# A change to a kernel

A Trainium2 kernel in raw Bass. Each change is traced through the code before it is run; then its result is given, and at the end why.

## The inputs

From the reference program:

~~~python
D_MODEL = 1024
BATCH = 1
SEQ = 512
DEPTH = 2
CHUNK = 64
N_MIXERS = 2
N_SSD_LAYERS = (DEPTH + 1) // 2
N_SWA_LAYERS = DEPTH // 2
EPS = 1e-6
D_FF = 4 * D_MODEL
SSD_HEAD_DIM = 64
SSD_INNER = (3 * D_MODEL) // 2
SSD_HEADS = SSD_INNER // SSD_HEAD_DIM
SSD_GROUPS = 4
SSD_STATE = 128
SSD_CONV = 4
SSD_GN = SSD_GROUPS * SSD_STATE
SSD_CONV_DIM = SSD_INNER + 2 * SSD_GN
SSD_IN = SSD_INNER + SSD_CONV_DIM + SSD_HEADS
SWA_HEAD_DIM = 64
SWA_Q_HEADS = D_MODEL // SWA_HEAD_DIM
SWA_KV_HEADS = 4
SWA_WINDOW = 128
SWA_WINDOW_CHUNKS = SWA_WINDOW // CHUNK
SWA_Q_WIDTH = SWA_Q_HEADS * SWA_HEAD_DIM
SWA_KV_WIDTH = SWA_KV_HEADS * SWA_HEAD_DIM
SWA_IN = SWA_Q_WIDTH + 2 * SWA_KV_WIDTH
MEM_TOKENS = 256
MEM_HEADS = 4
MEM_HEAD_DIM = 128
MEM_WIDTH = MEM_HEADS * MEM_HEAD_DIM
REL_BUCKETS = 32
REL_MAX_DIST = 128
kernel_name = "hybrid_ssd_swa_sink_memxattn_trunk"
~~~

The reference program's inputs, by name, type and shape:

~~~text
x: float32 [1, 512, 1024]
mem: float32 [1, 256, 1024]
ssd_w_in: float32 [1, 1024, 4632]
ssd_conv_w: float32 [1, 4, 2560]
ssd_conv_b: float32 [1, 2560]
ssd_dt_bias: float32 [1, 24]
ssd_A_log: float32 [1, 24]
ssd_D: float32 [1, 24]
ssd_gate_norm: float32 [1, 1536]
ssd_w_out: float32 [1, 2048, 1024]
swa_w_in: float32 [1, 1024, 2048]
swa_sinks: float32 [1, 16]
swa_w_out: float32 [1, 1536, 1024]
rel_bias: float32 [32, 16]
mem_norm: float32 [2, 1024]
w_mem_kv: float32 [2, 1024, 1024]
norm_mix_pre: float32 [2, 1024]
norm_mix_post: float32 [2, 1024]
norm_mlp_pre: float32 [2, 1024]
norm_mlp_post: float32 [2, 1024]
w_up: float32 [2, 1024, 4096]
w_down: float32 [2, 4096, 1024]
~~~

## The kernel

This version passes the check below. Parts that the changes do not touch are left out, as marked.

~~~python
import math
from contextlib import ExitStack
import numpy as np
import concourse.bass as bass
from concourse import mybir
F32 = mybir.dt.float32
F32R = mybir.dt.float32r
ALU = mybir.AluOpType
ACT = mybir.ActivationFunctionType
AX = mybir.AxisListType
P = 128
T, D, FF, M = 512, 1024, 4096, 256
KT, NT, MT = D // P, T // P, M // P
EPS = 1e-6
HD, SH, SG, SR = 64, 24, 4, 6
# ... lines 16 to 19 left out
QH, KVH, CH = 16, 4, 64
NCH = T // CH
MH = 4
NBUCKET, REL = 32, 192
LOOK = 3
B_MEM, N_MEM = 0, 0
B_Z, N_Z, G_Z = 4, 4, 3
B_X, N_X, G_X = 7, 7, 5
B_Q0, N_Q0 = 12, 12
# ... lines 29 to 36 stand in the diff
ARENA = 211968
POOL = 83968
R_RAW, R_ABS, R_E, R_1E, R_LN, R_E1, R_T, R_Q, R_DT, R_DA, R_CS, R_AFT, R_TOT, R_A = range(14)
U0 = [0, 16, 24, 32, 40]
S0 = [0, 8, 16, 24, 32]
def bucket_onehot():
# ... lines 43 to 48 left out
def build(nc, a, out):
    ctx = ExitStack()
    with ctx:
        def sem(name):
            return ctx.enter_context(nc.semaphore(name))
        base = (nc.sbuf_base + 31) // 32 * 32
        ctx.enter_context(nc.sbuf_tensor("arena", [P, ARENA // 4], F32))
        pool = base + POOL
        at = [base]
        def put(name, shape, dt=F32, off=None):
            size = int(np.prod(shape[1:])) * 4
            where = at[0] if off is None else pool + int(off * 1024)
            assert where + size <= base + ARENA, name
            if off is None:
                at[0] += (size + 31) // 32 * 32
            return nc.alloc_sbuf_tensor_at(name, shape, dt, offset=where)
# ... lines 65 to 68 left out
        kv_at = at[0]
        memKT = [put(f"memKT{i}", [P, MH, M]) for i in range(2)]
        memV = [put(f"memV{i}", [P, MT, MH * P]) for i in range(2)]
        ident = put("ident", [P, P])
        upper = put("upper", [P, P])
        after = put("after", [P, P])
# ... lines 75 to 77 left out
        small_at = at[0]
        small = put("small", [P, 14, NT * SH])
        msum = put("msum", [P, 4, 16])
# ... lines 81 to 105 left out
        qmT0 = put("qmT0", [P, MH, T], F32, 64)
# ... lines 107 to 112 left out
        ymhi0 = put("ymhi0", [P, MH, T], F32R, 72)
        ymlo0 = put("ymlo0", [P, MH, T], F32R, 80)
# ... lines 115 to 125 left out
        mp0 = [put(f"mp0{i}", [P, 2, M], F32, 88 + 2 * i) for i in range(2)]
        mpT0 = [put(f"mpT0{i}", [P, MT, T], F32, 94 + 4 * i) for i in range(2)]
# ... lines 128 to 133 left out
        rstd = put("rstd", [P, T], F32, 88)
        sqsum = put("sqsum", [P, T], F32, 90)
        hidhi = put("hidhi", [P, 4, 4, T], F32R, 24)
        hidlo = put("hidlo", [P, 4, 4, T], F32R, 56)
        kT = put("kT", [CH, KVH, T], F32, 0)
        V = put("V", [P, NT, KVH * CH], F32, 8)
        V2 = put("V2", [P, NT, KVH * CH], F32, 12)
        qmT1 = put("qmT1", [P, MH, T], F32, 16)
# ... lines 142 to 152 stand in the diff
        o_tok = put("o_tok", [P, NT, D], F32, 24)
        g_mem, g_mix_pre, g_mix_post, g_mlp_pre, g_mlp_post = (
            [par[:, 16 * j + 8 * i:16 * j + 8 * i + 8] for i in range(2)] for j in range(5))
        g_gate = par[:, 80:92]
        conv_w = par[:, 92:172].rearrange("p (w j b) -> p w j b", w=TAPS, b=4)
        conv_b = par[:, 172:192].rearrange("p (j b) -> p j b", b=4)
        G = [ctx.enter_context(nc.psum_tensor(f"G{i}", [P, 512], F32)) for i in range(4)]
        X = [ctx.enter_context(nc.psum_tensor(f"X{i}", [P, 512], F32)) for i in range(4)]
        Ybank, Obank, Sbank = [X[2], G[1]], [X[3], G[2]], G[0]
# ... lines 162 to 165 left out
        bank_free = [sem(f"bank_free{i}") for i in range(4)]
# ... lines 167 to 198 left out
        ma_s, ma_neg, ma_exp, ma_p, ma_tr, ma_pT, ma_o, ma_hi, ma_lo = (
            sem(n) for n in ("ma_s", "ma_neg", "ma_exp", "ma_p", "ma_tr", "ma_pT", "ma_o", "ma_hi", "ma_lo"))
        hidsq_done, hhi_done, hid_done = sem("hidsq_done"), sem("hhi_done"), sem("hid_done")
        v2_done = sem("v2_done")
        a_s, a_sb, a_neg, a_exp, a_p, a_tr, a_pT, a_o, a_hi, a_lo = (
# ... lines 204 to 207 left out
        def group_ready(eng, n, p_end, b):
            if b < 3:
                eng.wait_ge(out_ready, 3 * n + b + 1)
            else:
                eng.wait_ge(panel_done, p_end)
        block = ctx.enter_context(nc.Block())
        @block.sync
        def _(sp):
            def load(src, blk, q):
                if not (isinstance(blk, int) and 4 * blk + q < 2):
                    sp.wait_ge(lo_done, 4 * blk + q - 1)
                sp.dma_start(raw[q % 2][:, :, :], src).then_inc(raw_in[q % 2], 16)
            def view(w, c0, groups):
                return w[:, c0:c0 + 512 * groups].rearrange("(q k p) (j n) -> q j p k n", k=2, p=P, n=512)
# ... lines 222 to 241 left out
            v = view(a["ssd_w_out"][0], 0, 2)
            with sp.Fori(0, 2) as j:
                for q in range(8):
                    load(v[q, j], B_W0 + 2 * j + q // 4, q % 4)
            def mlp(i, blk):
                up = view(a["w_up"][i], 0, 8)
                down = a["w_down"][i].rearrange("(f q k p) (j n) -> f q j p k n", f=2, q=8, k=2, n=512)
                for f in range(2):
                    with sp.Fori(0, 4) as j:
                        for q in range(4):
                            load(up[q, 4 * f + j], blk + 8 * f + j, q)
                    with sp.Fori(0, 2) as j:
                        for q in range(8):
                            load(down[f, q, j], blk + 8 * f + 4 + 2 * j + q // 4, q % 4)
            mlp(0, B_F0)
# ... lines 257 to 269 stand in the diff
            mlp(1, B_F1)
            o = out[0].rearrange("(t p) d -> p t d", p=P)
            for x in range(KT // 2):
                cols = slice(2 * P * x, 2 * P * x + 2 * P)
                for half in range(2):
                    sp.wait_ge(o_copied[half], x + 1)
                sp.dma_start(o[:, :, cols], o_tok[:, :, cols]).then_inc(o_sent, 16)
            sp.wait_ge(o_sent, 16 * (KT // 2))
        @block.gpsimd
        def _(ps):
            ps.memset(ident[:, :], 0.0).then_inc(pool_step, 1)
# ... lines 281 to 283 left out
            ps.affine_select(out=ident[:, :], in_=ident[:, :], compare_op=ALU.not_equal, fill=1.0,
# ... lines 285 to 338 left out
        def _(act):
            rows = (("mem_norm", 0, 16), ("norm_mix_pre", 16, 16), ("norm_mix_post", 32, 16),
# ... lines 341 to 362 left out
            def ahead(blk, qs=range(4)):
                for q in qs:
                    hi(blk + (q + LOOK) // 4, (q + LOOK) % 4)
# ... lines 366 to 457 left out
            for b in range(4):
                group_ready(act, N_Q0, 4 * B_Q0 + 4, b)
                act.activation(qmT0[:, b, :], G[b][:, :], ACT.Copy, scale=float(P) ** -0.5).then_inc(bank_free[b], 1)
            act.wait_ge(cs_mm, 3)
            act.activation(small[:, R_CS:R_TOT + 1, :],
                           X[1][:, 0:3 * NT * SH].rearrange("p (a n) -> p a n", a=3), ACT.Exp).then_inc(cs_exp, 1)
            def gate_square(u):
                c, g = divmod(u, SG)
                act.wait_ge(s_gated, u + 1)
                act.activation(ysq[:, :], sz_t[:, c, 384 * g:384 * g + 384], ACT.Square,
                               accum_out=gsum[:, 0, u:u + 1]).then_inc(s_gsq, 1)
            for c in range(NT):
# ... lines 470 to 472 left out
                act.activation(Btok[:, :, :], G[3][:, :].rearrange("p (a n) -> p a n", a=SG),
                               ACT.Copy).then_inc(s_bread, 1)
                for g in range(SG):
                    u = SG * c + g
                    for r in range(2):
# ... lines 478 to 480 left out
                        act.activation(Eseg[r][:, :, :], X[r][:, 0:384].rearrange("p (a n) -> p a n", a=3),
                                       ACT.Exp).then_inc(s_exp, 1)
                    if u >= 2:
                        if u >= 3:
                            act.wait_ge(s_gsq, u - 2)
                        gate_square(u - 2)
            for u in (14, 15):
                act.wait_ge(s_gsq, u)
                gate_square(u)
# ... lines 490 to 511 stand in the diff
                act.dma_start(bias[CH * s:CH * s + CH, :, :], rowsv[s][:, :, 0:P]).then_inc(bias_in, 16)
            for f in range(12):
                act.wait_ge(y_tr, f + 1)
                act.activation(y0hi[:, f, :], X[f % 2][:, :], ACT.Copy, scale=g_gate[:, f:f + 1]).then_inc(y_hi, 1)
            def post_square(m, k, buf, src):
# ... lines 517 to 519 left out
            def out_proj(n0, blk, pan, m):
                act.activation(eps[:, 4:5], eps[:, 0:1], ACT.Sqrt)
                for j in range(2):
                    for q in range(pan):
                        x = pan * j + q
                        ahead(blk + x // 4, (x % 4,))
                    for b in range(4):
                        group_ready(act, n0 + j, 4 * blk + pan * (j + 1), b)
                        act.activation(outT[:, j, b, :], G[b][:, :], ACT.Copy).then_inc(bank_free[b], 1)
                        act.wait_ge(bank_free[b], n0 + j + 1)
                        post_square(m, 4 * j + b, sq[b % 2][:, :], outT[:, j, b, :])
            def mlp(i, n0, blk):
                def up(f, j, first=False):
# ... lines 533 to 538 left out
                    def square(b):
                        act.wait_ge(bank_free[b], n0 + 6 * f + j + 1)
# ... lines 541 to 552 left out
                for f in range(2):
                    with act.Fori(1 - f, 4) as j:
                        up(f, j)
                    for j in range(2):
# ... lines 557 to 559 left out
                        for b in range(4):
                            if f == 0:
                                group_ready(act, n, 4 * b0 + 8, b)
                                act.activation(outT[:, j, b, :], G[b][:, :], ACT.Copy).then_inc(bank_free[b], 1)
                            else:
                                act.wait_ge(bank_free[b], n + 1)
# ... lines 566 to 574 left out
            ahead(B_KV, (1, 2))
            root_row(3)
            ahead(B_KV, (3,))
            for b in (2, 3):
                group_ready(act, N_KV, 4 * B_KV + 4, b)
                for t in (2 * b - 4, 2 * b - 3):
# ... lines 581 to 591 stand in the diff
                    act.activation(sc[u % 2][:, r, 0:w], sc[u % 2][:, r, 0:w], ACT.Exp,
# ... lines 593 to 614 stand in the diff
            pre_norm(4, g_mlp_pre[1])
            mlp(1, N_F1, B_F1)
            root_column(6)
            for k in range(0, KT, 2):
                act.wait_ge(o_tr, k + 1)
                act.activation(o_tok[:, :, P * k:P * k + P], G[k % 4][:, :].rearrange("p (t n) -> p t n", t=NT),
                               ACT.Copy).then_inc(o_copied[0], 1)
        @block.vector
        def _(dve):
            steps = [0]
            def link(ins):
                steps[0] += 1
                ins.then_inc(dve_step, 1)
                dve.wait_ge(dve_step, steps[0])
            def lo(blk, q):
# ... lines 630 to 632 left out
                dve.tensor_tensor(wlo[q][:, :, :], raw[q % 2][:, :, :], whi[q][:, :, :].bitcast(F32),
                                  ALU.subtract).then_inc(lo_done, 1)
            def ahead(blk, qs=range(4)):
                for q in qs:
                    lo(blk + (q + LOOK) // 4, (q + LOOK) % 4)
            def u_tiles(c0, src, gain, rt, bufs, hi_t, lo_t):
                def u_lo(k):
                    dve.wait_ge(uhi_ready, c0 + k + 1)
                    dve.tensor_tensor(lo_t[:, k, :], bufs[k % 2][:, 0:cols], hi_t[:, k, :].bitcast(F32),
                                      ALU.subtract).then_inc(ulo_ready, 1)
# ... lines 643 to 787 left out
            def finish(u):
# ... lines 789 to 801 left out
                dve.scalar_tensor_tensor(out=zv, in0=yacc[:, gh, :].rearrange("p h d -> p (h d)"), scalar=0.5,
                                         in1=zv, op0=ALU.mult, op1=ALU.mult).then_inc(s_gated, 1)
# ... lines 804 to 812 left out
            for c in range(NT):
# ... lines 814 to 817 left out
                for j in range(3):
                    dve.wait_ge(s_tr, 4 * c + j + 1)
                    hs = slice(8 * j, 8 * j + 8)
                    xv = G[j][:, :].rearrange("p (h d) -> p h d", d=HD)
                    dve.tensor_tensor(Xdt[:, hs, :], xv, dt[:, c, hs].unsqueeze(2).to_broadcast([P, 8, HD]),
                                      ALU.mult).then_inc(s_xread, 1)
                    dve.tensor_tensor(yacc[:, hs, :], xv, bcast[:, 2, hs].unsqueeze(2).to_broadcast([P, 8, HD]),
                                      ALU.mult).then_inc(s_xread, 1)
                dve.wait_ge(s_xread, 6 * (c + 1))
                dve.wait_ge(s_cb, c + 1)
                dve.tensor_tensor(CBm[:, :, :], G[3][:, :].rearrange("p (g l) -> p g l", g=SG),
                                  upper[:, :].unsqueeze(1).to_broadcast([P, SG, P]), ALU.mult).then_inc(s_cbm, 1)
                dve.wait_ge(s_cbm, c + 1)
                masked(SG * c)
                for g in range(1, SG):
# ... lines 833 to 862 stand in the diff
                c, g = divmod(u, SG)
                zv = sz_t[:, c, 384 * g:384 * g + 384]
                dve.tensor_scalar(zv, zv, gsum[:, 1, u:u + 1], None, ALU.mult).then_inc(gate_done, 1)
            for f in range(12):
                dve.wait_ge(y_hi, f + 1)
                dve.scalar_tensor_tensor(out=y0lo[:, f, :], in0=X[f % 2][:, :], scalar=g_gate[:, f:f + 1],
                                         in1=y0hi[:, f, :].bitcast(F32), op0=ALU.mult,
                                         op1=ALU.subtract).then_inc(y_lo, 1)
            def out_proj(blk, pan, m):
                for j in range(2):
                    for q in range(pan):
                        x = pan * j + q
                        ahead(blk + x // 4, (x % 4,))
                    for b in range(4):
                        post_add(m, 4 * j + b)
            def mlp(i, n0, blk):
                def up(f, j, first=False):
# ... lines 880 to 886 left out
                    def relu(b):
                        group_ready(dve, n0 + 6 * f + j, 4 * (blk + 8 * f + j) + 4, b)
                        dve.scalar_tensor_tensor(out=ub[b % 2][:, :], in0=G[b][:, :], scalar=0.0,
                                                 in1=rstd[:, :], op0=ALU.max, op1=ALU.mult).then_inc(bank_free[b], 1)
# ... lines 891 to 902 left out
                for f in range(2):
                    with dve.Fori(1 - f, 4) as j:
                        up(f, j)
                    for j in range(2):
# ... lines 907 to 909 left out
                        if f == 1:
                            for b in range(4):
                                group_ready(dve, n, 4 * b0 + 8, b)
                                dve.wait_ge(bank_free[b], n0 + 5 + j)
                                dve.tensor_tensor(outT[:, j, b, :], G[b][:, :], outT[:, j, b, :],
                                                  ALU.add).then_inc(bank_free[b], 1)
# ... lines 916 to 922 left out
            ahead(B_KV, (1, 2))
            pre_root(3)
            ahead(B_KV, (3,))
            dve.wait_ge(rstd_ready, 2)
            for b in range(2):
                group_ready(dve, N_KV, 4 * B_KV + 4, b)
                for s in range(2):
# ... lines 930 to 950 stand in the diff
                link(dve.tensor_copy(sinkb[half, 0, :], sink_row[half, :].rearrange("p (r s) -> p r s", s=2)[:, :, s]))
# ... lines 952 to 958 stand in the diff
                if u >= 2:
                    dve.wait_ge(a_tr, u - 1)
                s = X[u % 2][:, :].rearrange("p (r n) -> p r n", r=4)
                parts = [(0, P, 0)] if c % 2 else [(0, CH, CH), (CH, CH, 0)][:1 + (c > 0)]
                for to, n, frm in parts:
                    last = dve.scalar_tensor_tensor(out=sc[u % 2][:, :, to:to + n], in0=s[:, :, to:to + n],
                                                    scalar=float(CH) ** -0.5, in1=bias[:, heads, frm:frm + n],
                                                    op0=ALU.mult, op1=ALU.add)
                last.then_inc(a_sb, 1)
                dve.wait_ge(a_sb, u + 1)
                link(dve.tensor_reduce(satt[:, 0, cols], sc[u % 2][:, :, 0:w], AX.X, ALU.max))
                link(dve.scalar_tensor_tensor(out=satt[:, 1, cols], in0=satt[:, 0, cols], scalar=-1.0,
# ... lines 971 to 977 stand in the diff
                link(dve.reciprocal(satt[:, 5, cols], satt[:, 5, cols]))
# ... lines 979 to 998 stand in the diff
            post_norm(3, g_mlp_post[1])
            for k in range(1, KT, 2):
                dve.wait_ge(o_tr, k + 1)
                dve.tensor_copy(o_tok[:, :, P * k:P * k + P],
                                G[k % 4][:, :].rearrange("p (t n) -> p t n", t=NT)).then_inc(o_copied[1], 1)
        @block.tensor
        def _(pe):
            def gemm(n, blk, panels, form, x_wait, q0=0, after_bank=None):
                for q in range(panels):
                    s = (q0 + q) % 4
                    pe.wait_ge(lo_done, 4 * blk + q0 + q + 1)
                    x_wait(2 * q)
                    x_wait(2 * q + 1)
                    for b in range(4):
                        if q == 0 and not (isinstance(n, int) and n == 0):
                            pe.wait_ge(bank_free[b], n)
                        for k in range(2):
                            kt = 2 * q + k
                            todo = form(b, s, k, kt)
                            for x, (o, st, mv, fresh) in enumerate(todo):
                                mm = pe.matmul(o, st, mv, start=(kt == 0 and fresh),
                                               stop=(q == panels - 1 and k == 1), skip_group_check=True)
                        if b == 3:
                            mm.then_inc(panel_done, 1)
                        elif q == panels - 1:
                            mm.then_inc(out_ready, 1)
                        if after_bank is not None:
                            after_bank(q, b)
            def weights_still(x_of):
                def form(b, s, k, kt):
                    xh, xl = x_of(kt)
                    cols = slice(P * b, P * b + P)
                    o = G[b][:, 0:xh.shape[1]]
                    return [(o, whi[s][:, k, cols], xh, True), (o, whi[s][:, k, cols], xl, False),
                            (o, wlo[s][:, k, cols], xh, False)]
                return form
            def x_still(hi_t, lo_t):
                def form(b, s, k, kt):
                    rows = slice(P * b, P * b + P)
# ... lines 1038 to 1041 left out
            def x_still_mem(hi_t, lo_t):
                def form(b, s, k, kt):
                    rows, cols = slice(P * (b // 2), P * (b // 2) + P), slice(M * (b % 2), M * (b % 2) + M)
# ... lines 1045 to 1049 left out
            def keys_values(b, s, k, kt):
# ... lines 1051 to 1053 left out
                for t in range(2):
                    rows = slice(P * (2 * b - 4 + t), P * (2 * b - 4 + t) + P)
# ... lines 1056 to 1060 left out
            def u_of(kt):
                return uhi[:, kt, :], ulo[:, kt, :]
            def u_wait(c0):
                return lambda kt: pe.wait_ge(ulo_ready, c0 + kt + 1)
# ... lines 1065 to 1071 left out
            def mean_column(n):
                for t in range(NT):
                    mm = pe.matmul(X[0][:, t:t + 1], sqsum[:, P * t:P * t + P], mean[:, 0:1], start=True, stop=True)
# ... lines 1075 to 1084 left out
            def pre_mean(m):
                def after_bank(q, b):
                    if (q, b) == (2, 1):
                        pe.wait_ge(hsq_added, 7 * (m - 1))
                        mean_column(2 * m - 3)
                    if (q, b) == (3, 0):
                        pe.wait_ge(h_ready, 8 * m + 8)
                        root_row(2 * m - 3)
# ... lines 1093 to 1101 left out
            for j in range(4):
                for x in range(4):
                    k, t = 2 * j + x // 2, x % 2
                    tr = pe.transpose(G[j][:, P * x:P * x + P], mem_tok[:, t, P * k:P * k + P], ident[:, :])
# ... lines 1106 to 1109 left out
            for k in range(KT):
# ... lines 1111 to 1114 left out
                for t in range(NT):
                    tr = pe.transpose(X[1 + k % 3][:, P * t:P * t + P], x_tok[:, t, P * k:P * k + P], ident[:, :])
# ... lines 1117 to 1125 left out
            for t in range(NT):
                rows = slice(P * t, P * t + P)
                for k in range(KT):
                    for x, (st, mv) in enumerate(((uhi, dthi), (ulo, dthi), (uhi, dtlo))):
                        mm = pe.matmul(X[0][:, SH * t:SH * t + SH], st[:, k, rows], mv[:, k, :],
# ... lines 1131 to 1148 left out
            def unit(u):
# ... lines 1150 to 1164 left out
                for r in range(2):
                    pe.wait_ge(s_m, 2 * u + r + 1)
                    for x in range(3):
                        h = 3 * r + x
                        mm = pe.matmul(Ybank[g % 2][:, HD * h:HD * h + HD], Mseg[r][:, x, :], Xdt[:, SR * g + h, :],
                                       start=True, stop=True)
                mm.then_inc(s_y, 1)
            pe.wait_ge(xbc_done, 20)
            pe.wait_ge(cs_exp, 1)
            for c in range(NT):
                chunk = slice(P * c, P * c + P)
                for j in range(4):
                    if c == 0:
                        pe.wait_ge(bank_free[j], N_Q0 + 1)
# ... lines 1179 to 1182 left out
                    for x in range(4):
                        ct = 4 * j + x
                        tr = pe.transpose(G[j][:, P * x:P * x + P], xbc_t[:, ct, chunk], ident[:, :])
                    tr.then_inc(s_tr, 1)
                segments(SG * c)
                pe.wait_ge(s_bread, c + 1)
                for g in range(SG):
                    mm = pe.matmul(G[3][:, P * g:P * g + P], xbc_t[:, 12 + g, chunk], xbc_t[:, 16 + g, chunk],
                                   start=True, stop=True)
                mm.then_inc(s_cb, 1)
                pe.wait_ge(s_xread, 6 * (c + 1))
                for g in range(SG):
# ... lines 1195 to 1234 stand in the diff
                    pe.wait_ge(ma_exp, 16)
                if f >= 2:
                    pe.wait_ge(y_lo, f - 1)
                for t in range(NT):
                    tr = pe.transpose(X[f % 2][:, P * t:P * t + P], sz_t[:, t, P * f:P * f + P], ident[:, :])
                tr.then_inc(y_tr, 1)
            def y0_of(kt):
                if kt < 12:
                    return y0hi[:, kt, :], y0lo[:, kt, :]
                return ymhi0[:, kt - 12, :], ymlo0[:, kt - 12, :]
            def y0_wait(kt):
                if kt < 12:
                    pe.wait_ge(y_lo, kt + 1)
                else:
                    pe.wait_ge(ma_lo, kt - 11)
            for j in range(2):
# ... lines 1251 to 1254 left out
                gemm(N_W0 + j, B_W0 + 2 * j, 8, weights_still(y0_of), y0_wait)
            def mlp(i, n0, blk):
                def hid_of(kt):
                    return hidhi[:, kt // 4, kt % 4, :], hidlo[:, kt // 4, kt % 4, :]
                for f in range(2):
                    if f == 0:
                        gemm(n0, blk, 4, weights_still(u_of), u_wait(U0[2 * i + 2]), after_bank=pre_mean(2 * i + 2))
                    with pe.Fori(1 - f, 4) as j:
                        gemm(n0 + 6 * f + j, blk + 8 * f + j, 4, weights_still(u_of), u_wait(U0[2 * i + 2]))
                    with pe.Fori(0, 2) as j:
                        gemm(n0 + 6 * f + 4 + j, blk + 8 * f + 4 + 2 * j, 8, weights_still(hid_of),
                             lambda kt: pe.wait_ge(hid_done, 32 * i + 16 * f + kt + 1))
            post_mean(0)
# ... lines 1268 to 1278 stand in the diff
                for r in range(4):
                    kv = (4 * hf + r) // 2
                    st = qT[:, 4 * hf + r, c, :, :].rearrange("p s q -> p (s q)")
                    if c % 2:
                        parts = [(0, P, slice(CH * c - CH, CH * c + CH))]
                    else:
                        parts = [(0, CH, now), (CH, CH, before)][:1 + (c > 0)]
                    for to, n, keys in parts:
                        mm = pe.matmul(X[u % 2][:, P * r + to:P * r + to + n], st, kT[:, kv, keys],
# ... lines 1288 to 1294 stand in the diff
                    pe.wait_ge(a_lo, u)
                vals = V if c % 2 else V2
                for g in range(2):
                    kv = 2 * hf + g
                    for s in range(2):
                        mm = pe.matmul(X[3][CH * s:CH * s + CH, P * g:P * g + P],
# ... lines 1301 to 1327 stand in the diff
                return ymhi1[:, kt - 8, :], ymlo1[:, kt - 8, :]
            def y1_wait(kt):
                if kt < 8:
                    pe.wait_ge(a_lo, 2 * NCH)
                else:
                    pe.wait_ge(ma_lo, 4 + kt - 7)
            for j in range(2):
                gemm(N_W1 + j, B_W1 + j, 6, weights_still(y1_of), y1_wait, q0=2 * j)
# ... lines 1336 to 1338 left out
            for k in range(KT):
# ... lines 1340 to 1342 left out
                for t in range(NT):
                    tr = pe.transpose(G[k % 4][:, P * t:P * t + P], hT[:, k, P * t:P * t + P], ident[:, :])
                tr.then_inc(o_tr, 1)
# ... lines 1346 to 1361 left out
~~~

## The check

Each version is built for the chip and then run in the instruction-level simulator with its race detector on. The run must end, and the outputs must be finite and agree with the reference within bounds. A version can fail by a data race, a semaphore race, a deadlock, NaN or inf, wrong values, a read of memory that it has not written, or a refusal by the build. The simulator fills memory that was never written with NaN and refuses most reads of bytes that still belong to an earlier tile.

## Change 1, to the kernel above

~~~diff
--- before.py
+++ after.py
@@ -29,8 +29,9 @@
 B_W0, N_W0 = 13, 13
 B_F0, N_F0 = 17, 15
 B_KV, N_KV = 33, 27
-B_Q, N_Q = 34, 28
-B_Q1, N_Q1 = 36, 30
+B_QA, N_QA = 34, 28
+B_Q1, N_Q1 = 35, 29
+B_QB, N_QB = 36, 30
 B_W1, N_W1 = 37, 31
 B_F1, N_F1 = 40, 33
 N_PANELS = 4 * (B_F1 + 16)
@@ -142,11 +143,11 @@
         y1hi = put("y1hi", [P, 8, T], F32R, 24)
         y1lo = put("y1lo", [P, 8, T], F32R, 40)
         qT = put("qT", [CH, QH // 2, NCH, 2, CH], F32, 56)
-        mp1 = [put(f"mp1{i}", [P, 2, M], F32, 84 + 2 * i) for i in range(2)]
+        mp1 = [put(f"mp1{i}", [P, 2, M], F32, 88 + 2 * i) for i in range(2)]
         ymhi1 = put("ymhi1", [P, MH, T], F32R, 92)
         ymlo1 = put("ymlo1", [P, MH, T], F32R, 100)
-        sc = [put(f"sc{i}", [P, 4, P], F32, 108 + 2 * i) for i in range(2)]
-        pT = [put(f"pT{i}", [P, 4, 2, CH], F32, 112 + 2 * i) for i in range(2)]
+        sc = [put(f"sc{i}", [P, 4, P], F32, 72 + 2 * i) for i in range(2)]
+        pT = [put(f"pT{i}", [P, 4, 2, CH], F32, 76 + 2 * i) for i in range(2)]
         mpT1 = [put(f"mpT1{i}", [P, MT, T], F32, 116 + 4 * i) for i in range(2)]
         bias = nc.alloc_sbuf_tensor_at("bias", [P, 8, P], F32, offset=kv_at)
         satt = nc.alloc_sbuf_tensor_at("satt", [P, 6, 64], F32, offset=small_at)
@@ -257,13 +258,10 @@
             v = view(a["swa_w_in"][0], QH * CH, 1)
             for q in range(4):
                 load(v[q, 0], B_KV, q)
-            v = view(a["swa_w_in"][0], 0, 2)
-            with sp.Fori(0, 2) as j:
+            for blk, c0 in ((B_QA, 0), (B_Q1, (QH + 2 * KVH) * CH), (B_QB, 512)):
+                v = view(a["swa_w_in"][0], c0, 1)
                 for q in range(4):
-                    load(v[q, j], B_Q + j, q)
-            v = view(a["swa_w_in"][0], (QH + 2 * KVH) * CH, 1)
-            for q in range(4):
-                load(v[q, 0], B_Q1, q)
+                    load(v[q, 0], blk, q)
             v = view(a["swa_w_out"][0], 0, 2)
             for n in range(12):
                 load(v[n % 6, n // 6], B_W1 + n // 4, n % 4)
@@ -490,22 +488,28 @@
             act.wait_ge(s_gsq, 16)
             act.activation(gsum[:, 1, :], gsum[:, 0, :], ACT.Sqrt, bias=eps[:, 0:1],
                            scale=SG / SI).then_inc(gate_root, 1)
-            def mem_attention(i, mp, mpT, yh):
-                for h in range(MH):
-                    for tp in range(2):
-                        act.wait_ge(ma_neg, 8 * i + 2 * h + tp + 1)
-                        for t in range(2):
-                            j = 4 * h + 2 * tp + t
-                            act.activation(mp[tp][:, t, :], X[tp][:, M * t:M * t + M], ACT.Exp,
-                                           bias=msum[:, 1, j:j + 1],
-                                           accum_out=msum[:, 2, j:j + 1]).then_inc(ma_exp, 1)
-                    for tp in range(2):
-                        act.wait_ge(ma_tr, 8 * i + 2 * h + tp + 1)
-                        act.activation(mpT[h % 2][:, :, 256 * tp:256 * tp + 256],
-                                       X[2][:, :].rearrange("p (m n) -> p m n", m=MT), ACT.Copy).then_inc(ma_pT, 1)
-                    act.wait_ge(ma_o, 4 * i + h + 1)
-                    act.activation(yh[:, h, :], X[3][:, :], ACT.Copy).then_inc(ma_hi, 1)
-            mem_attention(0, mp0, mpT0, ymhi0)
+            def memory_step(i, mp, mpT, yh, B, n):
+                h, tp = divmod(n, 2)
+                if tp == 0 and h >= 1:
+                    memory_out(i, yh, B, h - 1)
+                act.wait_ge(ma_neg, 8 * i + n + 1)
+                if n >= 2:
+                    act.wait_ge(ma_tr, 8 * i + n - 1)
+                for t in range(2):
+                    j = 4 * h + 2 * tp + t
+                    act.activation(mp[tp][:, t, :], B[tp][:, M * t:M * t + M], ACT.Exp,
+                                   bias=msum[:, 1, j:j + 1], accum_out=msum[:, 2, j:j + 1]).then_inc(ma_exp, 1)
+                act.wait_ge(ma_tr, 8 * i + n + 1)
+                act.activation(mpT[h % 2][:, :, 256 * tp:256 * tp + 256],
+                               B[2][:, :].rearrange("p (m n) -> p m n", m=MT), ACT.Copy).then_inc(ma_pT, 1)
+            def memory_out(i, yh, B, h):
+                act.wait_ge(ma_o, 4 * i + h + 1)
+                act.activation(yh[:, h, :], B[3][:, :], ACT.Copy).then_inc(ma_hi, 1)
+            def memory_end(i, yh, B):
+                memory_out(i, yh, B, MH - 1)
+            for n in range(2 * MH):
+                memory_step(0, mp0, mpT0, ymhi0, X, n)
+            memory_end(0, ymhi0, X)
             act.wait_ge(rel_out, 16)
             rowsv = skew[:, CH - 1:CH - 1 + CH * (REL - 1)].rearrange("(r s) (q n) -> s q r n", s=2, n=REL - 1)
             for s in range(2):
@@ -581,11 +585,8 @@
                     va = act.activation(V[:, t, :], G[b][:, 256 * (t % 2):256 * (t % 2) + 256],
                                         ACT.Copy, scale=rcol[:, 1, t:t + 1])
                 va.then_inc(bank_free[b], 1)
-            for j in range(2):
-                ahead(B_Q + j)
-            ahead(B_Q1)
             def w_exp(u):
-                w = P if u >= 2 else CH
+                w = P if u % NCH else CH
                 act.wait_ge(a_neg, u + 1)
                 act.activation(satt[:, 2, 4 * u:4 * u + 4], satt[:, 4, 4 * u:4 * u + 4], ACT.Exp).then_inc(a_exp, 1)
                 for r in range(4):
@@ -593,22 +594,31 @@
                                    bias=satt[:, 1, 4 * u + r:4 * u + r + 1],
                                    accum_out=satt[:, 3, 4 * u + r:4 * u + r + 1]).then_inc(a_exp, 1)
             def w_out(u):
-                c, hf = divmod(u, 2)
+                hf, c = divmod(u, NCH)
                 act.wait_ge(a_o, u + 1)
                 act.activation(y1hi[:, 4 * hf:4 * hf + 4, CH * c:CH * c + CH],
                                X[3][:, 0:256].rearrange("p (r q) -> p r q", r=4), ACT.Copy).then_inc(a_hi, 1)
-            w_exp(0)
-            for u in range(2 * NCH):
+            def w_step(u):
                 if u + 1 < 2 * NCH:
                     w_exp(u + 1)
-                w = P if u >= 2 else CH
+                w = P if u % NCH else CH
                 act.wait_ge(a_tr, u + 1)
                 act.activation(pT[u % 2][0:w, :, :, :],
                                X[2][0:w, :].rearrange("p (r s q) -> p r s q", r=4, s=2), ACT.Copy).then_inc(a_pT, 1)
                 if u >= 1:
                     w_out(u - 1)
+            ahead(B_QA)
+            ahead(B_Q1, (0,))
+            w_exp(0)
+            for u in range(7):
+                ahead(B_Q1 + (u + 1) // 4, ((u + 1) % 4,))
+                w_step(u)
+            for u in range(7, 2 * NCH):
+                w_step(u)
+                if u < 2 * NCH - 1:
+                    memory_step(1, mp1, mpT1, ymhi1, G, u - 7)
             w_out(2 * NCH - 1)
-            mem_attention(1, mp1, mpT1, ymhi1)
+            memory_end(1, ymhi1, G)
             out_proj(N_W1, B_W1, 6, 2)
             root_column(4)
             hi(B_F1, 3)
@@ -833,30 +843,31 @@
                     masked(SG * c + g)
                     finish(SG * c + g - 1)
                 finish(SG * c + SG - 1)
-            def mem_attention(i, mp, yh, yl):
-                def maxima(h):
-                    for tp in range(2):
-                        j = 4 * h + 2 * tp
-                        dve.wait_ge(ma_s, 8 * i + 2 * h + tp + 1)
-                        link(dve.tensor_reduce(msum[:, 0, j:j + 2], X[tp][:, :].rearrange("p (t n) -> p t n", t=2),
-                                               AX.X, ALU.max))
-                        dve.tensor_scalar(msum[:, 1, j:j + 2], msum[:, 0, j:j + 2], -1.0, None,
-                                          ALU.mult).then_inc(ma_neg, 1)
-                maxima(0)
-                for h in range(MH):
-                    for tp in range(2):
-                        j = 4 * h + 2 * tp
-                        dve.wait_ge(ma_exp, 16 * i + 4 * h + 2 * tp + 2)
-                        link(dve.reciprocal(msum[:, 3, j:j + 2], msum[:, 2, j:j + 2]))
-                        dve.tensor_tensor(mp[tp][:, :, :], mp[tp][:, :, :],
-                                          msum[:, 3, j:j + 2].unsqueeze(2).to_broadcast([P, 2, M]),
-                                          ALU.mult).then_inc(ma_p, 1)
-                    if h + 1 < MH:
-                        maxima(h + 1)
-                    dve.wait_ge(ma_hi, 4 * i + h + 1)
-                    dve.tensor_tensor(yl[:, h, :], X[3][:, :], yh[:, h, :].bitcast(F32),
-                                      ALU.subtract).then_inc(ma_lo, 1)
-            mem_attention(0, mp0, ymhi0, ymlo0)
+            def maxima(i, B, n):
+                j = 2 * n
+                dve.wait_ge(ma_s, 8 * i + n + 1)
+                link(dve.tensor_reduce(msum[:, 0, j:j + 2], B[n % 2][:, :].rearrange("p (t n) -> p t n", t=2),
+                                       AX.X, ALU.max))
+                dve.tensor_scalar(msum[:, 1, j:j + 2], msum[:, 0, j:j + 2], -1.0, None, ALU.mult).then_inc(ma_neg, 1)
+            def memory_lo(i, yh, yl, B, h):
+                dve.wait_ge(ma_hi, 4 * i + h + 1)
+                dve.tensor_tensor(yl[:, h, :], B[3][:, :], yh[:, h, :].bitcast(F32), ALU.subtract).then_inc(ma_lo, 1)
+            def memory_step(i, mp, yh, yl, B, n):
+                h, tp = divmod(n, 2)
+                if n == 0:
+                    maxima(i, B, 0)
+                if tp == 0 and h >= 1:
+                    memory_lo(i, yh, yl, B, h - 1)
+                if n + 1 < 2 * MH:
+                    maxima(i, B, n + 1)
+                j = 2 * n
+                dve.wait_ge(ma_exp, 16 * i + 2 * n + 2)
+                link(dve.reciprocal(msum[:, 3, j:j + 2], msum[:, 2, j:j + 2]))
+                dve.tensor_tensor(mp[tp][:, :, :], mp[tp][:, :, :],
+                                  msum[:, 3, j:j + 2].unsqueeze(2).to_broadcast([P, 2, M]), ALU.mult).then_inc(ma_p, 1)
+            for n in range(2 * MH):
+                memory_step(0, mp0, ymhi0, ymlo0, X, n)
+            memory_lo(0, ymhi0, ymlo0, X, MH - 1)
             dve.wait_ge(gate_root, 1)
             link(dve.reciprocal(gsum[:, 1, :], gsum[:, 1, :]))
             for u in range(4 * SG):
@@ -930,21 +941,17 @@
                     half = slice(CH * s, CH * s + CH)
                     tt = dve.tensor_tensor(kT[:, 2 * b + s, :], G[b][half, :], rstd[half, :], ALU.mult)
                 tt.then_inc(bank_free[b], 1)
-            for j in range(2):
-                ahead(B_Q + j)
+            def queries(n, blk, j):
                 for b in range(4):
-                    group_ready(dve, N_Q + j, 4 * (B_Q + j) + 4, b)
+                    group_ready(dve, n, 4 * blk + 4, b)
                     for s in range(2):
                         half = slice(CH * s, CH * s + CH)
                         tt = dve.tensor_tensor(qT[:, 4 * j + b, :, s, :],
                                                G[b][half, :].rearrange("p (c q) -> p c q", q=CH),
                                                rstd[half, :].rearrange("p (c q) -> p c q", q=CH), ALU.mult)
                     tt.then_inc(bank_free[b], 1)
-            ahead(B_Q1)
-            for b in range(4):
-                group_ready(dve, N_Q1, 4 * B_Q1 + 4, b)
-                dve.scalar_tensor_tensor(out=qmT1[:, b, :], in0=G[b][:, :], scalar=float(P) ** -0.5,
-                                         in1=rstd[:, :], op0=ALU.mult, op1=ALU.mult).then_inc(bank_free[b], 1)
+            ahead(B_QA)
+            queries(N_QA, B_QA, 0)
             dve.wait_ge(sink_in, 16)
             for s in range(2):
                 half = slice(CH * s, CH * s + CH)
@@ -952,7 +959,7 @@
             link(dve.tensor_scalar(sinkb[:, 1, :], sinkb[:, 0, :], -1.0, None, ALU.mult))
             dve.wait_ge(bias_in, 32)
             def w_scores(u):
-                c, hf = divmod(u, 2)
+                hf, c = divmod(u, NCH)
                 w = P if c > 0 else CH
                 cols, heads = slice(4 * u, 4 * u + 4), slice(4 * hf, 4 * hf + 4)
                 dve.wait_ge(a_s, u + 1)
@@ -971,7 +978,7 @@
                                               in1=sinkb[:, 1, heads], op0=ALU.mult, op1=ALU.min))
                 dve.tensor_tensor(satt[:, 4, cols], satt[:, 1, cols], sinkb[:, 0, heads], ALU.add).then_inc(a_neg, 1)
             def w_norm(u):
-                w = P if u >= 2 else CH
+                w = P if u % NCH else CH
                 cols = slice(4 * u, 4 * u + 4)
                 dve.wait_ge(a_exp, 5 * u + 5)
                 link(dve.tensor_tensor(satt[:, 5, cols], satt[:, 2, cols], satt[:, 3, cols], ALU.add))
@@ -979,20 +986,34 @@
                 dve.tensor_tensor(sc[u % 2][:, :, 0:w], sc[u % 2][:, :, 0:w],
                                   satt[:, 5, cols].unsqueeze(2).to_broadcast([P, 4, w]), ALU.mult).then_inc(a_p, 1)
             def w_lo(u):
-                c, hf = divmod(u, 2)
+                hf, c = divmod(u, NCH)
                 where = (slice(None), slice(4 * hf, 4 * hf + 4), slice(CH * c, CH * c + CH))
                 dve.wait_ge(a_hi, u + 1)
                 dve.tensor_tensor(y1lo[where], X[3][:, 0:256].rearrange("p (r q) -> p r q", r=4),
                                   y1hi[where].bitcast(F32), ALU.subtract).then_inc(a_lo, 1)
-            w_scores(0)
-            for u in range(2 * NCH):
+            def w_step(u):
                 if u + 1 < 2 * NCH:
                     w_scores(u + 1)
                 w_norm(u)
                 if u >= 1:
                     w_lo(u - 1)
+            ahead(B_Q1, (0,))
+            w_scores(0)
+            for u in range(7):
+                ahead(B_Q1 + (u + 1) // 4, ((u + 1) % 4,))
+                w_step(u)
+                if u == 2:
+                    for b in range(4):
+                        group_ready(dve, N_Q1, 4 * B_Q1 + 4, b)
+                        dve.scalar_tensor_tensor(out=qmT1[:, b, :], in0=G[b][:, :], scalar=float(P) ** -0.5,
+                                                 in1=rstd[:, :], op0=ALU.mult, op1=ALU.mult).then_inc(bank_free[b], 1)
+            queries(N_QB, B_QB, 1)
+            for u in range(7, 2 * NCH):
+                w_step(u)
+                if u < 2 * NCH - 1:
+                    memory_step(1, mp1, ymhi1, ymlo1, G, u - 7)
             w_lo(2 * NCH - 1)
-            mem_attention(1, mp1, ymhi1, ymlo1)
+            memory_lo(1, ymhi1, ymlo1, G, MH - 1)
             out_proj(B_W1, 6, 2)
             post_norm(2, g_mix_post[1], g_mlp_pre[1], B_F1)
             mlp(1, N_F1, B_F1)
@@ -1195,40 +1216,44 @@
                     if g + 1 < SG:
                         segments(SG * c + g + 1)
                     unit(SG * c + g)
-            def mem_attention(i, mp, mpT, q):
-                def scores(h):
-                    for tp in range(2):
-                        if h >= 1:
-                            pe.wait_ge(ma_exp, 16 * i + 4 * h - 4 + 2 * tp + 2)
-                        for t in range(2):
-                            rows = slice(P * (2 * tp + t), P * (2 * tp + t) + P)
-                            mm = pe.matmul(X[tp][:, M * t:M * t + M], q[:, h, rows], memKT[i][:, h, :],
-                                           start=True, stop=True)
-                        mm.then_inc(ma_s, 1)
-                scores(0)
-                for h in range(MH):
-                    if h + 1 < MH:
-                        scores(h + 1)
-                    for tp in range(2):
-                        n = 8 * i + 2 * h + tp
-                        pe.wait_ge(ma_p, n + 1)
-                        if n >= 1:
-                            pe.wait_ge(ma_pT, n)
-                        for mt in range(MT):
-                            for t in range(2):
-                                tr = pe.transpose(X[2][:, 256 * mt + P * t:256 * mt + P * t + P],
-                                                  mp[tp][:, t, P * mt:P * mt + P], ident[:, :])
-                        tr.then_inc(ma_tr, 1)
-                    pe.wait_ge(ma_pT, 8 * i + 2 * h + 2)
-                    if 4 * i + h >= 1:
-                        pe.wait_ge(ma_lo, 4 * i + h)
-                    for mt in range(MT):
-                        mm = pe.matmul(X[3][:, :], memV[i][:, mt, P * h:P * h + P], mpT[h % 2][:, mt, :],
-                                       start=(mt == 0), stop=(mt == MT - 1))
-                    mm.then_inc(ma_o, 1)
+            def memory_scores(i, q, B, n):
+                h, tp = divmod(n, 2)
+                if n >= 2:
+                    pe.wait_ge(ma_exp, 16 * i + 2 * n - 2)
+                for t in range(2):
+                    rows = slice(P * (2 * tp + t), P * (2 * tp + t) + P)
+                    mm = pe.matmul(B[tp][:, M * t:M * t + M], q[:, h, rows], memKT[i][:, h, :],
+                                   start=True, stop=True)
+                mm.then_inc(ma_s, 1)
+            def memory_values(i, mpT, B, h):
+                pe.wait_ge(ma_pT, 8 * i + 2 * h + 2)
+                if 4 * i + h >= 1:
+                    pe.wait_ge(ma_lo, 4 * i + h)
+                for mt in range(MT):
+                    mm = pe.matmul(B[3][:, :], memV[i][:, mt, P * h:P * h + P], mpT[h % 2][:, mt, :],
+                                   start=(mt == 0), stop=(mt == MT - 1))
+                mm.then_inc(ma_o, 1)
+            def memory_step(i, mp, mpT, q, B, n):
+                h, tp = divmod(n, 2)
+                if n == 0:
+                    memory_scores(i, q, B, 0)
+                if n + 1 < 2 * MH:
+                    memory_scores(i, q, B, n + 1)
+                if tp == 0 and h >= 1:
+                    memory_values(i, mpT, B, h - 1)
+                pe.wait_ge(ma_p, 8 * i + n + 1)
+                if 8 * i + n >= 1:
+                    pe.wait_ge(ma_pT, 8 * i + n)
+                for mt in range(MT):
+                    for t in range(2):
+                        tr = pe.transpose(B[2][:, 256 * mt + P * t:256 * mt + P * t + P],
+                                          mp[tp][:, t, P * mt:P * mt + P], ident[:, :])
+                tr.then_inc(ma_tr, 1)
             pe.wait_ge(s_exp, 32)
             pe.wait_ge(s_yread, 16)
-            mem_attention(0, mp0, mpT0, qmT0)
+            for n in range(2 * MH):
+                memory_step(0, mp0, mpT0, qmT0, X, n)
+            memory_values(0, mpT0, X, MH - 1)
             for f in range(12):
                 if f == 0:
                     pe.wait_ge(gate_done, 16)
@@ -1268,11 +1293,9 @@
             mlp(0, N_F0, B_F0)
             post_mean(1)
             gemm(N_KV, B_KV, 4, keys_values, u_wait(U0[3]), after_bank=pre_mean(3))
-            for j in range(2):
-                gemm(N_Q + j, B_Q + j, 4, weights_still(u_of), u_wait(U0[3]))
-            gemm(N_Q1, B_Q1, 4, weights_still(u_of), u_wait(U0[3]))
+            gemm(N_QA, B_QA, 4, weights_still(u_of), u_wait(U0[3]))
             def w_scores(u):
-                c, hf = divmod(u, 2)
+                hf, c = divmod(u, NCH)
                 if u >= 2:
                     pe.wait_ge(a_sb, u - 1)
                 now, before = slice(CH * c, CH * c + CH), slice(CH * c - CH, CH * c)
@@ -1288,7 +1311,7 @@
                                        start=True, stop=True)
                 mm.then_inc(a_s, 1)
             def w_values(u):
-                c, hf = divmod(u, 2)
+                hf, c = divmod(u, NCH)
                 w = P if c > 0 else CH
                 pe.wait_ge(a_pT, u + 1)
                 if u >= 1:
@@ -1301,27 +1324,46 @@
                                        vals[0:w, c // 2, CH * kv:CH * kv + CH],
                                        pT[u % 2][0:w, 2 * g:2 * g + 2, s, :], start=True, stop=True)
                 mm.then_inc(a_o, 1)
-            pe.wait_ge(v2_done, 2)
-            for b in range(4):
-                pe.wait_ge(bank_free[b], N_Q1)
-            w_scores(0)
-            for u in range(2 * NCH):
-                if u + 1 < 2 * NCH:
-                    w_scores(u + 1)
-                w = P if u >= 2 else CH
+            def w_transposes(u):
+                w = P if u % NCH else CH
                 pe.wait_ge(a_p, u + 1)
                 if u >= 1:
                     pe.wait_ge(a_pT, u)
                 for r in range(4):
                     tr = pe.transpose(X[2][0:w, P * r:P * r + P], sc[u % 2][:, r, 0:w], ident[:, :])
                 tr.then_inc(a_tr, 1)
-                if u >= 1:
-                    w_values(u - 1)
+            def behind(u0):
+                def after_bank(q, b):
+                    u = u0 + q
+                    if u < 0:
+                        if b == 3:
+                            for x in range(4):
+                                pe.wait_ge(bank_free[x], N_QA + 1)
+                            w_scores(0)
+                    elif b == 0:
+                        w_scores(u + 1)
+                    elif b == 1 and u >= 1:
+                        if u == 1:
+                            pe.wait_ge(v2_done, 2)
+                        w_values(u - 1)
+                    elif b == 2:
+                        w_transposes(u)
+                return after_bank
+            gemm(N_Q1, B_Q1, 4, weights_still(u_of), u_wait(U0[3]), after_bank=behind(-1))
+            gemm(N_QB, B_QB, 4, weights_still(u_of), u_wait(U0[3]), after_bank=behind(3))
+            for u in range(7, 2 * NCH):
+                if u == 7:
+                    for b in range(4):
+                        pe.wait_ge(bank_free[b], N_QB + 1)
+                if u + 1 < 2 * NCH:
+                    w_scores(u + 1)
+                w_values(u - 1)
+                w_transposes(u)
+                if u < 2 * NCH - 1:
+                    memory_step(1, mp1, mpT1, qmT1, G, u - 7)
             w_values(2 * NCH - 1)
-            for b in range(4):
-                pe.wait_ge(bank_free[b], N_Q1 + 1)
-            pe.wait_ge(a_lo, 2 * NCH)
-            mem_attention(1, mp1, mpT1, qmT1)
+            memory_values(1, mpT1, G, MH - 1)
+            pe.wait_ge(ma_lo, 2 * MH)
             def y1_of(kt):
                 if kt < 8:
                     return y1hi[:, kt, :], y1lo[:, kt, :]
~~~

### Trace

1. Hunks in diff order.
   - Block constants: `B_Q` and `B_Q1` become `B_QA, N_QA = 34, 28`, `B_Q1, N_Q1 = 35, 29`, `B_QB, N_QB = 36, 30`.
   - Arena: `mp1` moves to 88 KiB, `sc` to 72, `pT` to 76.
   - sp: the load order becomes QA, Q1, QB.
   - act: memory attention is split into `memory_step`, `memory_out` and `memory_end`. Window units become `hf, c = divmod(u, NCH)`. Weight splits interleave with units 0..6, and memory steps run beside units 7..14 on banks G.
   - vector: the same split, plus `queries`, with QB between units 6 and 7.
   - tensor: the same split, with `behind(u0)` putting units inside the Q1 and QB gemms.

2. Block numbers. The old blocks were 34, 35 (queries) and 36 (memory query). The new ones are 34, 35, 36, loaded from columns 0, 1536, 512. The `swa_w_out` loads follow the same count of 12 panels, and B_W1 = 37 is unchanged. Panel order and bank-use counts agree.

3. Weight splits. `ahead(B_QA)` splits panels through 4*35+2, `ahead(B_Q1, (0,))` splits 35's q=3, and u=0..6 splits 36's q=0 through 37's q=2. The QB gemm at q=0 needs `lo_done` 145, which is emitted before DVE's `w_step(0)`. No stall is seen here.

4. Do units inside Q1 deadlock? After q=0, b=3, PE waits for `bank_free[x]` >= 29, which `queries(N_QA, B_QA, 0)` gives. Then q=1 gives w_scores(1) and transposes(0); q=2 gives scores(2), values(0), transposes(1); q=3 gives scores(3), values(1), transposes(2). QB's q=0 waits for `bank_free[b]` >= 30, which DVE supplies after `w_step(2)`. That step needs a_s 4, a_exp 15 and a_hi 2, and a_hi 2 follows from values(1) and ACT's w_out(1). All of these are upstream of the wait, so there is no cycle.

5. Memory attention 0 in its new form. Scores n+1 overwrite B[tp] after `ma_exp >= 2n`, which covers step n-1. ACT rewrites mp[tp] after `ma_tr >= n-1`, which covers step n-2's transposes. mpT[h % 2] is rewritten after memory_out(h-1), so values(h-2) have finished. B[2] is guarded by `ma_pT >= n`, B[3] by `ma_lo >= h`. At n=2, PE issues scores(3) and then values(0); ACT's memory_out(0) waits for ma_o 1 and DVE's memory_lo(0) for ma_hi 1. The last trip, n=7, takes no scores, and values(3) come after it. This holds.

6. Memory attention 1 on G. PE waits for `bank_free[b]` >= 31 at u=7 before scores land in G[0]. In the tail, DVE's step 0 needs ma_s 9 and 10 and then ma_exp 18, while ACT gives the exps after ma_neg 9. The order is consistent on the three queues.

7. Arena placement, in KiB of the pool. `qT` is `[CH, QH // 2, NCH, 2, CH]` at 56. Per partition that is 8*8*2*64*4 = 32768 bytes, so it spans 56..88 on partitions 0..63. Each index of dim 1 takes 8*2*64*4 = 4096 bytes: indices 0..3 lie in 56..72, index 4 in 72..76, index 5 in 76..80. `sc[i]` is 4*128*4 = 2048 bytes, giving sc0 72..74 and sc1 74..76. `pT[i]` is 4*2*64*4 = 2048 bytes, giving 76..78 and 78..80. So sc lies on qT[:, 4] and pT on qT[:, 5]. The old 108..116 was disjoint from qT. The `put` assertion tests only the arena end, so the build does not object by that line.

8. Does time separate them? Units 0..7 have hf=0 and read qT indices 0..3 only, which is harmless before QB. But `queries(N_QB, B_QB, 1)` writes `qT[:, 4 * j + b, :, s, :]` with j=1, indices 4..7, straight after `w_step(6)`. At that point sc[1] holds the scores of unit 7 (written by w_scores(7) inside `w_step(6)`) and sc[0] holds the normalised unit 6.

9. Who else holds those bytes then?
   - ACT's w_exp(7) reads and writes `sc[u % 2][:, r, 0:w]` = sc[1] after `a_neg` 8. DVE's last wait on exps is `a_exp` 5*6+5 = 35, which covers unit 6; unit 7's exps bring it to 40. DVE reaches queries b=0 with only `group_ready(dve, 30, ..., 0)`, that is `out_ready` >= 91.
   - PE raises that at q=3, b=0 of the QB gemm, before w_scores(7) and before `w_transposes(6)`, which comes at b == 2 and reads sc[0]. No wait on `a_tr` 7 stands in front of DVE's write; the latest one, in w_scores(7), is `a_tr >= u - 1` = 6.
   - For b=1, index 5 covers pT[0], which ACT writes for unit 6 after a_tr 7 and PE reads in w_values(6). `out_ready` 92 orders neither.

   Thus DVE's write of qT[:, 4] is unordered with ACT's exp on sc[1] and with PE's read of sc[0]. The Trainium skill (The Big Picture) calls engines independent processors joined only by semaphores, and queue order on DVE says nothing of ACT or PE.

10. Does any later step save the data? No. Unit 8 has hf=1, and DVE's w_scores(8) writes sc[0] columns 0..63 of each head over qT[:, 4, 0..3]. PE's w_scores(9) reads `qT[:, 4, 1]` at 72.5 KiB, waiting only for `a_sb` 8, while unit 8 raises 9. That is a second unordered pair, and wrong queries even when timing is kind. The values would be wrong as well, but only at the output comparison.

11. Remaining moved buffers. `mp1` at 88 shares bytes with `rstd` (88..90) and `sqsum` (90..92). rstd's last printed use before the memory steps is queries QB, and ACT's exps into mp1[0] wait for ma_neg 9, which is later in DVE order. That closes. The u-tile placement is in left-out lines.

12. Weighing. The overlap of sc and pT with the upper half of qT is fixed by addresses, and the missing order holds on every schedule. It is met first as an unordered access pair at QB, before any output can be compared. No deadlock was found ahead of it. The forecast is a data race, with wrong values as the runner-up.

Verdict before the run: it fails with a data race (chance of passing: 3 in 100).

### Result

The version read memory that it had not written, or went out of bounds.

~~~text
RuntimeError: Attempt to read data for sbuf tensor pT0_153 (id: 111) accessed memory that's potentially conflicting with
  - qT_146 (line 65, 
~~~

## Trying a fix

Steps 7 and 9 of the trace name this fault. The message, cut after `line 65,`, is a read of `pT0`, at 76 KiB, conflicting with `qT`: QB's write of `qT[:, 5]` covers unit 6's `pT[0]` before `w_values(6)`. The new offsets of `sc` and `pT` set it off.

~~~diff
--- before.py
+++ after.py
@@ -143,5 +143,5 @@
         y1hi = put("y1hi", [P, 8, T], F32R, 24)
         y1lo = put("y1lo", [P, 8, T], F32R, 40)
-        qT = put("qT", [CH, QH // 2, NCH, 2, CH], F32, 56)
+        qT = put("qT", [CH, QH // 4, NCH, 2, CH], F32, 56)
         mp1 = [put(f"mp1{i}", [P, 2, M], F32, 88 + 2 * i) for i in range(2)]
         ymhi1 = put("ymhi1", [P, MH, T], F32R, 92)
@@ -947,5 +947,5 @@
                     for s in range(2):
                         half = slice(CH * s, CH * s + CH)
-                        tt = dve.tensor_tensor(qT[:, 4 * j + b, :, s, :],
+                        tt = dve.tensor_tensor(qT[:, b, :, s, :],
                                                G[b][half, :].rearrange("p (c q) -> p c q", q=CH),
                                                rstd[half, :].rearrange("p (c q) -> p c q", q=CH), ALU.mult)
@@ -1302,5 +1302,5 @@
                 for r in range(4):
                     kv = (4 * hf + r) // 2
-                    st = qT[:, 4 * hf + r, c, :, :].rearrange("p s q -> p (s q)")
+                    st = qT[:, r, c, :, :].rearrange("p s q -> p (s q)")
                     if c % 2:
                         parts = [(0, P, slice(CH * c - CH, CH * c + CH))]
~~~

`qT` shrinks to 56..72 KiB, so `sc` and `pT` at 72..80 are disjoint from it. QB's queries reuse the first half: its last reader is PE's `w_scores(7)`, and DVE waits for `a_s` 8 in `w_step(6)` before writing. Unit 8 reads only after `bank_free[b]` reaches 31. No count changes. The remaining risk is a second fault in the memory steps beside units 7 to 14, which the first run may not have reached; their waits look consistent. Chance of passing: 83 in 100.

The patched version passed the check.

The pass confirms that the overlap of `qT` with `sc` and `pT` was the fault; the patched version was not run on a chip. Step 9 of the trace names these bytes, but takes the fault for missing order. It cures that fault without a new wait: the existing wait for `a_s` 8 puts QB's writes behind `w_scores(7)`. No overlap in time or part of the change is given up, but the halves of `qT` now rely on that order. The parameter `j` of `queries` is unused and could go.

## Why change 1 failed

The deciding rule is the checker's, as the message shows it: most reads through one tensor of bytes that another has since written are refused. Before the change `sc` and `pT` stood at 108..116, clear of `qT`, and every window unit came after all the queries.

A chip would be harmed: by the code's own order, probabilities are replaced by queries (not run).

The trace in hindsight. Step 9 went wrong. It held that DVE reaches the queries "with only `group_ready(dve, 30, ..., 0)`" and treated the writes as unordered with ACT's exps, `w_transposes(6)` and the pT0 copy. It never followed `w_lo(5)` inside DVE's `w_step(6)`: that waits for `a_hi` 6, and ACT's `w_step(6)` raises it only after `w_exp(7)`, the wait for `a_tr` 7 and the pT copy. All three are therefore ordered before the queries. The later read in `w_values(6)` is ordered too, by `bank_free[b]` >= 31. What remains is an ordered overwrite, which is refused at the next read and is no race.

Step 10 is also false in calling its pair unordered: PE's `w_transposes(7)` waits for `a_p` 8, which DVE raises after writing sc[0] for unit 8, and `w_scores(9)` comes later on PE. That read would find overwritten queries, again in order. Nor would the wrong values show only at the output comparison, as step 10 has it: the checker refuses such a read. The patched version has neither overlap. Step 12 is false for the same reason: no order is missing at QB, so its forecast of a data race falls, and the overwrite is met at a read, before any output is compared.

Steps 7 and 8 had the right bytes and the right write, though by the wait on `a_hi` 6 sc[1] already holds unit 7's exponentials when the queries are written, not its scores.

To carry over. When a change moves buffers onto a tensor whose later part is still to be written, follow every wait between the buffers' earlier accesses and the overwrite, and between the overwrite and the next read, including those inside helper steps, on every engine. If the waits order all of these accesses, the fault to expect is a read of another tensor's bytes, not a race.
